# A change to a kernel

A Trainium2 kernel in Tile. Each change is traced through the code before it is run; then its result is given, and at the end why.

## The inputs

From the reference program:

~~~python
D_MODEL = 1024
BATCH = 1
SEQ = 256
DEPTH = 1
FOX_HEADS = 8
FOX_HEAD_DIM = 64
FOX_WIDTH = FOX_HEADS * FOX_HEAD_DIM
RET_HEADS = 4
RET_HEAD_DIM = 128
RET_WIDTH = RET_HEADS * RET_HEAD_DIM
MIX_WIDTH = FOX_WIDTH + RET_WIDTH
D_FF = 4 * D_MODEL
Q_BLOCK = 128
RET_CHUNK = 128
ROPE_BASE = 10000.0
EPS = 1e-6
N_MOD = 6
IN_COLS = 4 * FOX_WIDTH + FOX_HEADS + 4 * RET_WIDTH
DEPTH_2 = 2
NSA_HEADS = 8
NSA_KV_GROUPS = 2
NSA_HPG = NSA_HEADS // NSA_KV_GROUPS
NSA_HEAD_DIM = 64
NSA_WIDTH = NSA_HEADS * NSA_HEAD_DIM
NSA_KV_WIDTH = NSA_KV_GROUPS * NSA_HEAD_DIM
NSA_N_KV = 6
CMP_BLOCK = 32
CMP_STRIDE = 16
SEL_BLOCK = 64
SEL_TOP_N = 16
WINDOW = 512
NSA_QBLOCK = 64
POOL_WINDOWS = (2, 4, 8, 16)
POOL_GROUPS = len(POOL_WINDOWS)
POOL_WIDTH = D_MODEL - NSA_WIDTH
POOL_GROUP_DIM = POOL_WIDTH // POOL_GROUPS
A_IN = NSA_WIDTH + NSA_N_KV * NSA_KV_WIDTH + 3 * NSA_HEADS + POOL_WIDTH
GLA_HEADS = 4
GLA_KEY_WIDTH = D_MODEL // 2
GLA_VAL_WIDTH = D_MODEL
GLA_GATE_RANK = 16
def setup_inputs(seed=0):
    out = dict(first_inputs(seed))
    for name, value in second_inputs(seed + 1).items():
        if name != "x":
            out[name + "_2"] = value
    return out
def setup_inputs(seed=0):
    import zlib
    import numpy as np
    out = dict(_drawn_inputs(seed))
    spreads = {}
    factors = {'q_norm_gain': 8.0,
     'k_norm_gain': 8.0,
     'fox_out_gain': 8.0,
     'ret_out_gain': 7.239,
     'a_cmp_pos_2': 7.672,
     'a_cmp_b1_2': 54.69,
     'c_gate_b_2': 5.543}
    for name, (base, spread) in spreads.items():
        noise = np.random.default_rng([zlib.crc32(name.encode()), seed]).standard_normal(out[name].shape)
        drawn = base * np.exp(spread * noise) if base else spread * noise
        out[name] = __import__('jax').numpy.asarray(drawn.astype(out[name].dtype))
    for name, factor in factors.items():
        out[name] = (out[name] * factor).astype(out[name].dtype)
    return out
~~~

## The kernel

This version passes the check below. Parts that the changes do not touch are left out, as marked.

~~~python
import math
from functools import partial
from contextlib import ExitStack
from itertools import chain
import numpy as np
import concourse.bass as bass
import concourse.tile as tile
from concourse import mybir
from concourse._compat import with_exitstack
F32 = mybir.dt.float32
F32R = mybir.dt.float32r
BF16 = mybir.dt.bfloat16
U8 = mybir.dt.uint8
AF = mybir.ActivationFunctionType
ALU = mybir.AluOpType
AX = mybir.AxisListType
PSUM = bass.MemoryType.PSUM
P = 128
D = 1024
KT = 8
ALPHA = 4 ** 0.25
EPS = 1e-6
LN_EPS = 1e-5
NEG = -1e30
UNIT = 1088
T_AT = 8
NTS = 3
ENGINES = {mybir.EngineType.PE, mybir.EngineType.DVE, mybir.EngineType.Activation, mybir.EngineType.Pool}
C_ID, C_TRI, C_ONE, C_BTRI, C_SUF, C_MASK, C_GLA = (128 * i for i in range(7))
C_CMPA = 896
C_CMPM = C_CMPA + 32
C_END = C_CMPM + 32
V_C = 0
V_BADA = V_C + 8
V_GMIX = V_BADA + 16
V_GQ = V_GMIX + 8
V_GK = V_GQ + 1
V_BF = V_GK + 1
V_PSC = V_BF + 8
V_NG = V_PSC + 4
V_POS = V_NG + 8
V_B1 = V_POS + 32
V_END = V_B1 + 2
@with_exitstack
def net(ctx: ExitStack, tc: tile.TileContext, a: dict, out: bass.AP):
    nc = tc.nc
    nc.scalar.preload_act_table_set("natural_log_exp_and_others")
    one = ctx.enter_context(tc.tile_pool(name="one", bufs=1))
    wp = ctx.enter_context(tc.tile_pool(name="wp", bufs=1))
    sp = ctx.enter_context(tc.tile_pool(name="sp", bufs=1))
    ps = ctx.enter_context(tc.tile_pool(name="ps", bufs=1, space=PSUM))
    uid = [0]
    def nm(s):
        uid[0] += 1
        return f"{s}_{uid[0]}"
    class Scratch:
        def __init__(self, name, side="left"):
            self.guard = tc.tile_pool(name=name, bufs=1, side=side, reuse_waits="tile")
            self.pool = self.guard.__enter__()
        def __call__(self, tag, n, bufs, dt=F32, p=P):
            return self.pool.tile([P, n], dt, tag=tag, bufs=bufs, name=nm(tag))[:p]
        def close(self):
            self.guard.__exit__(None, None, None)
    def sm(n, s="sm", p=P):
        return sp.tile([P, 32], F32, tag="sm", bufs=24, name=nm(s))[:p, :n]
    def yt(s="y"):
        return sp.tile([P, 1024], F32, tag="y", bufs=2, name=nm(s))
    def natt(s="nat"):
        return sp.tile([P, 1024], F32, tag="nat", bufs=2, name=nm(s))
    def h32t():
        return sp.tile([P, 512], F32, tag="h32", bufs=2, name=nm("h32"))
    def xt(s="x"):
        return sp.tile([P, 1024], F32, tag="x", bufs=2, name=nm(s))
    def actT(s):
        return sp.tile([P, KT, 256], F32R, tag="actT", bufs=4, name=nm(s))
    def bank(tag):
        return lambda s="b": ps.tile([P, 512], F32, tag=tag, bufs=2, name=nm(s))
    bankA, bankO, bankL, bankT = (bank(t) for t in "AOLT")
    V, S, G, T = nc.vector, nc.scalar, nc.gpsimd, nc.tensor
    def tt(o, x, y, op, e=None):
        (e or V).tensor_tensor(o, x, y, op=op)
    def mm(o, l, r, start, stop):
        T.matmul(o, l, r, start=start, stop=stop)
    def mm3(o, lhs, rhs, start, stop):
        (lh, ll), (rh, rl) = lhs, rhs
        mm(o, lh, rl, start, False)
        mm(o, ll, rh, False, False)
        mm(o, lh, rh, False, stop)
    cst = one.tile([P, C_END], F32, name="cst")
    vec = one.tile([P, V_END], F32, name="vec")
    xs = [xt("x0"), xt("x1")]
    nc.sync.dma_start(vec, a["vec"])
    for t in range(2):
        nc.sync.dma_start(xs[t], a["x"][t * P:(t + 1) * P, :])
    nc.sync.dma_start(cst[:, :C_BTRI], a["cst"][:, :C_BTRI])
    ident = cst[:, C_ID:C_ID + P]
    tri = cst[:, C_TRI:C_TRI + P]
    ones = cst[:, C_ONE:C_ONE + P]
    identb = one.tile([P, P], BF16, name="identb")
    maskb = one.tile([P, P], BF16, name="maskb")
    glam = one.tile([P, P], U8, name="glam")
    def load(src, n, early=None):
        raw = wp.tile([P, UNIT], F32, tag="raw", bufs=3, name=nm("raw")) if early is None else early("er", UNIT, 6)
        nc.sync.dma_start(raw[:, :n], src)
        return raw[:, :n]
    def unit(src, n, e=None):
        return split(load(src, n), n, e)
    def wtile(n):
        hi = wp.tile([P, UNIT], F32R, tag="wh", bufs=6, name=nm("wh"))[:, :n]
        lo = wp.tile([P, UNIT], F32R, tag="wl", bufs=6, name=nm("wl"))[:, :n]
        return hi, lo
    def split(raw, n, e=None):
        hi, lo = wtile(n)
        S.copy(hi, raw)
        tt(lo, raw, hi.bitcast(F32), ALU.subtract, e)
        return hi, lo
    def rstd(v, n):
        y = sm(n, "rs")
        w = sm(n, "rw")
        S.activation(w, v, AF.Ln)
        S.activation(y, w, AF.Exp, scale=-0.5)
        if n == 1:
            V.tensor_scalar(w, y, y, v, op0=ALU.mult, op1=ALU.mult)
        else:
            tt(w, y, y, ALU.mult)
            tt(w, w, v, ALU.mult)
        V.tensor_scalar(w, w, -0.5, 1.5, op0=ALU.mult, op1=ALU.add)
        r = sm(n, "rr")
        tt(r, y, w, ALU.mult)
        return r
    def bc(v, n):
        return v.unsqueeze(2).to_broadcast([v.shape[0], v.shape[1], n])
    def g3(x, k):
        return x.rearrange("p (k n) -> p k n", k=k)
    def transposes(src, n=4):
        pt = bankT()
        for i in range(n):
            T.transpose(pt[:, i * P:(i + 1) * P], src[:, i * P:(i + 1) * P], ident)
        return pt
    def split_T(src, t, hi, lo, g=None, b=None, k0=0, nk=8):
        for h in range(nk // 4):
            pt = g3(transposes(src[:, h * 512:(h + 1) * 512]), 4)
            ks = slice(k0 + 4 * h, k0 + 4 * h + 4)
            ho, lo_ = hi[:, ks, t * P:(t + 1) * P], lo[:, ks, t * P:(t + 1) * P]
            if g is None:
                S.copy(ho, pt)
                tt(lo_, pt, ho.bitcast(F32), ALU.subtract)
                continue
            h32 = g3(h32t(), 4)
            tt(h32, pt, bc(g[:, ks], P), ALU.mult)
            if b is not None:
                tt(h32, h32, bc(b[:, ks], P), ALU.add)
            S.copy(ho, h32)
            tt(lo_, h32, ho.bitcast(F32), ALU.subtract)
    def pair(hi, lo, k, t):
        return hi[:, k, t * P:(t + 1) * P], lo[:, k, t * P:(t + 1) * P]
    class Units:
        def __init__(self, src, idx, ncol, nk):
            self.src, self.idx, self.ncol, self.nk, self.got, self.raw = src, idx, ncol, nk, {}, {}
        def load(self, u, early=None):
            self.raw[u] = load(self.src[self.idx + u, :, :self.nk * self.ncol], self.nk * self.ncol, early)
        def get(self, k, e=None):
            u = k // self.nk
            if u not in self.got:
                if u not in self.raw:
                    self.load(u)
                hi, lo = split(self.raw.pop(u), self.nk * self.ncol, e)
                self.got[u] = (g3(hi, self.nk), g3(lo, self.nk))
            hi, lo = self.got[u]
            return hi[:, k % self.nk], lo[:, k % self.nk]
    def proj_ts(h, us, t, bank=bankA):
        acc = bank("pj")
        for k in range(KT):
            mm3(acc[:, :us.ncol], pair(*h, k, t), us.get(k), k == 0, k == KT - 1)
        return acc
    def proj_steps(h, us, t, bank, use):
        acc = bank("pj")
        for k in range(KT):
            mm3(acc[:, :us.ncol], pair(*h, k, t), us.get(k), k == 0, k == KT - 1)
            if k == KT - 1:
                use(acc)
            yield us.ncol
    def proj_ws(h, src, idx, bank=bankA):
        acc = bank("pw")
        for j in range(2):
            hi, lo = unit(src[idx + j, :, :1024], 1024)
            hi, lo = g3(hi, KT), g3(lo, KT)
            o = acc[:, j * 256:(j + 1) * 256]
            for k in range(KT):
                mm(o, hi[:, k], h[1][:, k], k == 0, False)
                mm(o, lo[:, k], h[0][:, k], False, False)
                mm(o, hi[:, k], h[0][:, k], False, k == KT - 1)
        return g3(acc, 2)
    cs = one.tile([P, 8], F32, name="cs")
    e8 = sm(8)
    S.activation(e8, vec[:, V_C:V_C + 8], AF.Exp, scale=-1.0)
    V.tensor_scalar(e8, e8, 1.0, None, op0=ALU.add)
    r8 = sm(8)
    V.reciprocal(r8, e8)
    tt(cs, vec[:, V_C:V_C + 8], r8, ALU.mult)
    modb = one.tile([P, 16], F32, name="modb")
    for j in range(2):
        V.tensor_scalar(modb[:, j * 8:j * 8 + 8], vec[:, V_BADA + j * 8:V_BADA + j * 8 + 8], float(j), None, op0=ALU.add)
    modc = one.tile([P, 16], F32, name="modc")
    def rms_scale(x, t):
        junk = yt("sq")
        ss = sm(1)
        S.activation(junk, x, AF.Square, accum_out=ss)
        v = sm(1)
        V.tensor_scalar(v, ss, 1.0 / D, EPS, op0=ALU.mult, op1=ALU.add)
        return rstd(v, 1)
    p0 = Scratch("p0")
    hA = (actT("hAh"), actT("hAl"))
    ffw = p0("ffw", 64, 1)
    ffs = [p0(n, 64, 1, F32R) for n in ("ffh", "ffl")]
    accs, raws, ada, h32s, wraw, wts = {}, {}, {}, {}, {}, {}
    ffp = bankT("ffp")
    def ada_load(kb):
        raws[kb] = [p0("ra0", 1024, 6) for _ in range(2)]
        for i in range(2):
            nc.sync.dma_start(raws[kb][i], a["w_ada_m"][kb, i])
    def w_load(kb):
        wraw[kb] = (p0("wra", 1024, 3), p0("wrb", 512, 3))
        nc.sync.dma_start(wraw[kb][0], a["w_in_a"][kb, :, :1024])
        nc.sync.dma_start(wraw[kb][1], a["w_in_a"][kb, :, 1024:1536])
    def weights(kb):
        e = G if kb < KT - 1 else V
        ws = wts[kb] = []
        for raw, n in zip(wraw.pop(kb), (1024, 512)):
            hi, lo = wtile(n)
            S.copy(hi, raw)
            for c in range(0, n, 512):
                cs_ = slice(c, c + 512)
                tt(lo[:, cs_], raw[:, cs_], hi[:, cs_].bitcast(F32), ALU.subtract, e)
                ws.append((hi[:, cs_], lo[:, cs_]))
    def ada_fma(kb):
        accA = ada[kb] = p0("acc0", 256, 3)
        for k in range(KT):
            w = g3(raws[kb][k // 4], 4)[:, k % 4]
            if k == 0:
                V.tensor_scalar(accA, w, cs[:, 0:1], None, op0=ALU.mult)
            else:
                V.scalar_tensor_tensor(accA, w, cs[:, k:k + 1], accA, op0=ALU.mult, op1=ALU.add)
    def modulate(kb):
        accA = ada.pop(kb)
        pm = bankT("pm")
        for j in range(2):
            mm(pm[:, j:j + 1], accA[:, j * P:(j + 1) * P], ones[:, 0:1], True, True)
        for j in range(2):
            S.activation(modc[:, j * 8 + kb:j * 8 + kb + 1], pm[:, j:j + 1], AF.Identity,
                         bias=modb[:, j * 8 + kb:j * 8 + kb + 1])
        h32 = h32s[kb] = p0("h32k", 256, 2)
        for t in range(2):
            S.activation(h32[:, t * P:(t + 1) * P], xnT[t][:, kb * P:(kb + 1) * P], AF.Identity,
                         scale=modc[:, 8 + kb:9 + kb], bias=modc[:, kb:kb + 1])
        S.copy(hA[0][:, kb], h32)
    def low(kb):
        tt(hA[1][:, kb], h32s[kb], hA[0][:, kb].bitcast(F32), ALU.subtract)
    def project(kb):
        cols = wts.pop(kb)
        for c in range(3):
            for t in range(2):
                if kb == 0:
                    accs[t, c] = (bankA, bankO, bankL)[c]("acc")
                mm3(accs[t, c], pair(*hA, kb, t), cols[c], kb == 0, kb == KT - 1)
        fh, fl = (w[:, kb * 8:kb * 8 + 8] for w in ffs)
        mm(ffp[0:8, 0:256], fh, hA[1][:, kb], kb == 0, False)
        mm(ffp[0:8, 0:256], fl, hA[0][:, kb], False, False)
        mm(ffp[0:8, 0:256], fh, hA[0][:, kb], False, kb == KT - 1)
    ada_load(0)
    w_load(0)
    ada_load(1)
    w_load(1)
    ada_load(2)
    nc.sync.dma_start(ffw, a["w_ff"])
    xnT = [p0("xnT", 1024, 2) for _ in range(2)]
    def x_T(t, h, e):
        e(xnT[t][:, h * 512:(h + 1) * 512], transposes(xn[t][:, h * 512:(h + 1) * 512]))
    with tc.manual_schedule():
        rs = [rms_scale(xs[t], t) for t in range(2)]
        xn = [p0("xn", 1024, 2) for _ in range(2)]
        for t in range(2):
            S.activation(xn[t], xs[t], AF.Identity, scale=rs[t])
        x_T(0, 0, S.copy)
        x_T(0, 1, S.copy)
        ada_fma(0)
        weights(0)
        x_T(1, 0, S.copy)
        modulate(0)
        x_T(1, 1, V.tensor_copy)
        low(0)
        ada_fma(1)
        S.copy(ffs[0], ffw)
        tt(ffs[1], ffw, ffs[0].bitcast(F32), ALU.subtract, G)
        weights(1)
        for kb in range(KT):
            if kb + 3 < KT:
                ada_load(kb + 3)
            if kb + 2 < KT:
                w_load(kb + 2)
            if kb == 0:
                project(kb)
            if kb + 1 < KT:
                modulate(kb + 1)
            if kb > 0:
                project(kb)
            if kb + 2 < KT:
                ada_fma(kb + 2)
            if kb + 1 < KT:
                low(kb + 1)
            if kb + 2 < KT:
                weights(kb + 2)
    nc.sync.dma_start(cst[:, C_BTRI:], a["cst"][:, C_BTRI:])
    G.tensor_copy(identb, ident)
    G.tensor_copy(maskb, cst[:, C_MASK:C_MASK + P])
    G.tensor_copy(glam, cst[:, C_GLA:C_GLA + P])
    p0.close()
    p1 = Scratch("p1")
    def ada_vec(i, acc):
        for k in range(KT):
            raw = yt("rada")
            nc.sync.dma_start(raw, a["w_ada_r"][i, k])
            c = cs[:, k:k + 1]
            if k == 0:
                V.tensor_scalar(acc, raw, c, None, op0=ALU.mult)
            else:
                V.tensor_scalar(raw, raw, c, None, op0=ALU.mult)
                tt(acc, acc, raw, ALU.add, G)
            yield
    def mod_bc(j, g, plus=0.0):
        for h in range(2):
            hs = slice(h * 512, (h + 1) * 512)
            row = h32t()[0:1]
            nc.sync.dma_start(row, a["b_ada_r"][j:j + 1, hs])
            tt(g[0:1, hs], g[0:1, hs], row, ALU.add)
            pt = bankT("pg")
            mm(pt, ones, g[:, hs], True, True)
            S.activation(g[:, hs], pt, AF.Identity, bias=plus)
    def run(g):
        for _ in g:
            pass
    gq = one.tile([P, 1], F32, name="gq")
# ... lines 343 to 345 left out
    def fox_in(t):
# ... lines 347 to 360 left out
        S.activation(w, w, AF.Exp, scale=-1.0)
        S.activation(w, w, AF.Ln, bias=1.0)
        lf = one.tile([P, 8], F32, name=f"logf{t}")
        V.scalar_tensor_tensor(lf, z, 0.0, w, op0=ALU.min, op1=ALU.subtract)
        logf[t] = lf
        ss = sm(16)
        for j in range(2):
            sq = p1("sq", 512, 1)
            S.activation(g3(sq, 8), res[:, j, :, 0:64], AF.Square)
            V.tensor_reduce(ss[:, j * 8:j * 8 + 8], g3(sq, 8), axis=AX.X, op=ALU.add)
        v = sm(16)
        V.tensor_scalar(v, ss, 1.0 / 64, EPS, op0=ALU.mult, op1=ALU.add)
        r = rstd(v, 16)
        pc = bankT("cum")
# ... lines 375 to 393 left out
    def sigmoid(src, o):
        S.activation(o, src, AF.Exp, scale=-1.0)
        S.activation(o, o, AF.Ln, bias=1.0)
        S.activation(o, o, AF.Exp, scale=-1.0)
        return o
    def fox_core(t):
# ... lines 400 to 403 left out
        for b in range(8 // hb):
            lg = bankL("lg")
            lg4 = lg.rearrange("p (h k n) -> p h k n", h=hb, k=nk)
            for i in range(hb):
# ... lines 408 to 414 left out
            for i in range(hb):
                h = b * hb + i
                S.activation(g3(p, hb)[:, i], g3(lg, hb)[:, i], AF.Exp, bias=nmx[:, i:i + 1],
                             accum_out=rs[:, h:h + 1])
            pt = transposes(p)
            pT = p1("pT", 512, 2)
# ... lines 421 to 429 left out
        sq = p1("sq", 512, 1)
        S.activation(sq, o, AF.Square)
        ss = sm(8)
        V.tensor_reduce(ss, g3(sq, 8), axis=AX.X, op=ALU.add)
        tt(ss, ss, ri, ALU.mult)
        tt(ss, ss, ri, ALU.mult)
        V.tensor_scalar(ss, ss, 1.0 / 64, EPS, op0=ALU.mult, op1=ALU.add)
        r = rstd(ss, 8)
        tt(r, r, ri, ALU.mult)
        fo = p1("fo", 512, 2)
        tt(g3(fo, 8), g3(o, 8), bc(r, 64), ALU.mult)
        return fo
    def fox_out(t, fo, fog):
        tt(fo, fo, sigmoid(fog, p1("sig", 512, 1)), ALU.mult)
        split_T(fo, t, *mixed, g=gmix, k0=0, nk=4)
# ... lines 445 to 462 left out
    def ret_core(t):
        sts = []
        sbs = p1("aug", 1056, 2)
        for m in range(t + 1):
            st = bankL("st")
            for h in range(4):
                hs = slice(h * P, (h + 1) * P)
                mm(st[:, hs], rT[m, 1][:, hs], rT[t, 0][:, hs], True, True)
            sb = sbs[:, m * 512:(m + 1) * 512]
            tt(g3(sb, 4), g3(st, 4), g3(dec, 4)[:, :, (t - m) * P:(t - m + 1) * P], ALU.mult)
            sts.append(sb)
        o = bankO("ro")
        for h in range(4):
            hs = slice(h * P, (h + 1) * P)
            for m in range(t + 1):
                mm(o[:, hs], sts[m][:, hs], rv[m][:, hs], m == 0, m == t)
        return head_rms(o, 4, 1.0 / P, EPS, p1("sq", 512, 1), p1("ro", 512, 2))
    def head_rms(o, nh, inv, eps, sq, ro):
        S.activation(sq, o, AF.Square)
        ss = sm(nh)
        V.tensor_reduce(ss, g3(sq, nh), axis=AX.X, op=ALU.add)
        V.tensor_scalar(ss, ss, inv, eps, op0=ALU.mult, op1=ALU.add)
        r = rstd(ss, nh)
        tt(g3(ro, nh), g3(o, nh), bc(r, 512 // nh), ALU.mult)
        return ro
    def ret_out(t, ro, rg):
        s = sigmoid(rg, p1("sig", 512, 1))
        tt(s, s, rg, ALU.mult)
        tt(ro, ro, s, ALU.mult)
        split_T(ro, t, *mixed, g=gmix, k0=4, nk=4)
    for t in range(2):
        fox_in(t)
    grp = [Units(a["w_in_b"], 4 * i, 512, 2) for i in range(5)]
    for k in (0, 2):
        grp[0].get(k)
    gm = one.tile([P, 1024], F32, name="gm")
    run(ada_vec(0, gm))
    sfa, cfa = natt("sfa"), natt("cfa")
    run(ada_vec(1, sfa))
    run(ada_vec(2, cfa))
    fo, ro = {}, {}
    fo[0] = fox_core(0)
    for j in range(2):
        for t in range(2):
            ret_rope(t, j, proj_ts(hA, grp[j], t))
    fo[1] = fox_core(1)
    for t in range(2):
        acc = proj_ts(hA, grp[2], t)
        rv[t] = p1("rv", 512, 2)
        S.copy(rv[t], acc)
    for t in range(2):
        ro[t] = ret_core(t)
    for t in range(2):
        fox_out(t, fo[t], proj_ts(hA, grp[3], t, bankL))
    for t in range(2):
        ret_out(t, ro[t], proj_ts(hA, grp[4], t, bankL))
    class OutProj:
        def __init__(self, src, m):
            self.src, self.m, self.us, self.acc, self.did = src, m, {}, {}, {}
        def step(self, t, k, c):
            if t not in self.acc:
                self.acc[t] = [(bankA, bankO)[t]("wo") for _ in range(2)]
            if k not in self.us:
                self.us[k] = unit(self.src[k], 1024)
            hi, lo = self.us[k]
            did = self.did.setdefault((t, c), set())
            if k not in did:
                did.add(k)
                mm3(self.acc[t][c], pair(*self.m, k, t), (hi[:, HALF[c]], lo[:, HALF[c]]), len(did) == 1, len(did) == KT)
            return self.acc[t]
        def part(self, t, ks):
            for k in ks:
                for c in range(2):
                    self.step(t, k, c)
    def last_rows(ks):
        return [(k, c) for k in ks[:3] for c in range(2)] + [(k, c) for c in range(2) for k in ks[3:]]
    HALF = [slice(0, 512), slice(512, 1024)]
    def into_T(t, src, h):
        pts = [g3(transposes(src[:, HALF[c]]), 4) for c in range(2)]
        yield
        for c, pt in enumerate(pts):
            ho, lo = (x[:, 4 * c:4 * c + 4, t * P:(t + 1) * P] for x in h)
            S.copy(ho, pt)
            tt(lo, pt, ho.bitcast(F32), ALU.subtract)
    def handover(acc0, steps, chain_, us, work):
        V_, G_ = V, G
        units = [partial(u.get, k) for u in us for k in range(0, KT, u.nk)]
        done = [0]
        def work_to(n):
            while done[0] < n:
                c = next(work, None)
                if c is None:
                    return
                done[0] += c
        def steps_to(n):
            acc = None
            while len(steps) > 12 - n:
                acc = steps.pop(0)()
            return acc
        with tc.manual_schedule(engines=ENGINES):
            g = chain_(0, acc0)
            next(g)
            next(g)
            units[0](G_)
            acc1 = steps_to(4)
            next(g)
            units[1](G_)
            units[2](V_)
            steps_to(T_AT)
            next(g)
            run(g)
            units[3](G_)
            steps_to(max(9, T_AT))
            g = chain_(1, acc1)
            next(g)
            steps_to(12)
            next(g)
            units[4](G_)
            work_to(8 * 256)
            next(g)
            units[5](V_)
            work_to(16 * 256)
            next(g)
            run(g)
            work_to(1 << 30)
    def mlp(op, ks, chain_, w1a, w1b, w2, h, done, nxt=(), side=None):
        uT = {}
        pm = Scratch(nm("pm"))
        def preload(us):
            for u in us:
                for i in range(KT // u.nk):
                    u.load(i, pm)
        def relu2(o, src):
            r = pm("relu", 512, 2)[:, :src.shape[1]]
            S.activation(r, src, AF.Relu)
            tt(o, r, r, ALU.mult)
            return r
        ua = [Units(w1a, 2 * p, 256, 4) for p in range(NTS)]
        ur = {}
        def ts_pair(t, p):
            def use(acc):
                ur[t, p] = pm("ur", 256, 4)
                relu2(ur[t, p], acc[:, :256])
            return proj_steps(h, ua[p], t, bankL, use)
        def ts_T(t, p):
            if t == 0:
                uT[p] = (pm("uh", 512, 5, F32R), pm("ul", 512, 5, F32R))
            pt = g3(transposes(ur[t, p], 2)[:, :256], 2)
            ho, lo = (g3(x, 2)[:, :, t * P:(t + 1) * P] for x in uT[p])
            S.copy(ho, pt)
            tt(lo, pt, ho.bitcast(F32), ALU.subtract)
        preload(ua)
        for k, c in last_rows(ks):
            acc0 = op.step(0, k, c)
        handover(acc0, [partial(op.step, 1, k, c) for k, c in last_rows(ks)], chain_,
                 ua, chain(*(ts_pair(0, p) for p in range(NTS))))
        for p in range(NTS):
            ts_T(0, p)
            run(ts_pair(1, p))
        for p in range(NTS):
            ts_T(1, p)
        def m1(p):
            acc = proj_ws(h, w1b, 2 * (p - NTS), bankL)
            u = pm("u", 512, 2)
            r = relu2(u, acc.rearrange("p a n -> p (a n)"))
            uT[p] = (pm("uh", 512, 5, F32R), pm("ul", 512, 5, F32R))
            S.activation(uT[p][0], r, AF.Square)
            tt(uT[p][1], u, uT[p][0].bitcast(F32), ALU.subtract)
        ws = {}
        acc = {}
        def m2_step(t, f, c):
            p, j = divmod(f, 2)
            if f not in ws:
                ws[f] = unit(w2[f], 1024)
            hi, lo = ws[f]
            sl = slice(j * 256 + t * P, j * 256 + (t + 1) * P)
            if t not in acc:
                acc[t] = [(bankA, bankO)[t]("m2") for _ in range(2)]
            mm3(acc[t][c], (uT[p][0][:, sl], uT[p][1][:, sl]), (hi[:, HALF[c]], lo[:, HALF[c]]), f == 0, f == 31)
            return acc[t]
        def m2(f, t):
            for c in range(2):
                m2_step(t, f, c)
        for p in range(16):
            if p + 2 < 16 and p + 2 >= NTS:
                m1(p + 2)
            if p < 13:
                for t in range(2):
                    m2(2 * p, t)
                    m2(2 * p + 1, t)
            if side is not None:
                next(side, None)
        rows = last_rows(range(26, 32))
        preload(nxt)
        for f, c in rows:
            acc0 = m2_step(0, f, c)
        done(acc0, [partial(m2_step, 1, f, c) for f, c in rows])
        pm.close()
    hB = (actT("hBh"), actT("hBl"))
    def add_gated(x, banks, g, c):
        w = h32t()
        tt(w, banks[c], g[:, HALF[c]], ALU.mult)
        tt(x[:, HALF[c]], w, x[:, HALF[c]], ALU.add)
    op = OutProj(a["w_out"], mixed)
    for t in range(2):
        op.part(t, (0, 1))
    mod_bc(0, gm)
    mod_bc(1, sfa)
    mod_bc(2, cfa, 1.0)
    def chain_m1(t, banks):
        x, y, ss, v = xs[t], yt("y1"), sm(2), sm(1)
        for c in range(2):
            add_gated(x, banks, gm, c)
            S.activation(y[:, HALF[c]], x[:, HALF[c]], AF.Square, accum_out=ss[:, c:c + 1])
            if c == 0:
                yield
        V.tensor_scalar(v, ss[:, 0:1], ss[:, 1:2], 1.0 / D, op0=ALU.add, op1=ALU.mult)
        V.tensor_scalar(v, v, EPS, None, op0=ALU.add)
        yield
        for c in range(2):
            tt(y[:, HALF[c]], x[:, HALF[c]], cfa[:, HALF[c]], ALU.mult)
        r = rstd(v, 1)
        for c in range(2):
            V.scalar_tensor_tensor(y[:, HALF[c]], y[:, HALF[c]], r, sfa[:, HALF[c]], op0=ALU.mult, op1=ALU.add)
        yield
        yield from into_T(t, y, hB)
    p1.close()
    pgf = Scratch("pgf")
    gf = pgf("gf", 1024, 1)
    hC = (actT("hCh"), actT("hCl"))
    def gate_f():
        yield from ada_vec(3, gf)
        mod_bc(3, gf)
    def chain_m1o(t, banks):
        for c in range(2):
            add_gated(xs[t], banks, gf, c)
            yield
        yield
        yield from into_T(t, xs[t], hC)
    def ln_bc(i):
        r = []
        for j in range(2):
            x = natt()
            nc.sync.dma_start(x, a["ln_nat"][i + j].unsqueeze(0).to_broadcast([P, 1024]))
            r.append(x)
        return r
    def ln_chain(i, h=None, done=None):
        nat = ln_bc(i)
        def run_(t, banks):
            x, y, st, mv, v = xs[t], yt(), sm(12), sm(2), sm(1)
            for c in range(2):
                V.scalar_tensor_tensor(y[:, HALF[c]], x[:, HALF[c]], ALPHA, banks[c], op0=ALU.mult, op1=ALU.add)
                V.bn_stats(st[:, c * 6:c * 6 + 6], y[:, HALF[c]])
                if c == 0:
                    yield
            V.bn_aggr(mv, g3(st, 2))
            V.tensor_scalar(v, mv[:, 1:2], LN_EPS, None, op0=ALU.add)
            yield
            for c in range(2):
                V.scalar_tensor_tensor(y[:, HALF[c]], y[:, HALF[c]], mv[:, 0:1], nat[0][:, HALF[c]],
                                       op0=ALU.subtract, op1=ALU.mult)
            r = rstd(v, 1)
            for c in range(2):
                V.scalar_tensor_tensor(x[:, HALF[c]], y[:, HALF[c]], r, nat[1][:, HALF[c]], op0=ALU.mult, op1=ALU.add)
                if done is not None:
                    done(t, c, x)
            if h is not None:
                yield
                yield from into_T(t, x, h)
        return run_
    nsu = [Units(a["a_in_ts"], 2 * i, n, 4) for i, n in ((0, 256), (1, 268), (2, 268))]
    gat2 = one.tile([P, 48], F32, name="gat")
    gat = [gat2[:, 24 * t:24 * t + 24] for t in range(2)]
    vkv, un = {}, {}
    def nsa_in(i, t):
        def use(acc):
            if i == 0:
                vkv[t] = q2("vkv", 256, 2)
                S.copy(vkv[t], acc[:, :256])
            elif i == 1:
                un[t] = q2("un", 512, 2)
                S.activation(gat[t], acc[:, :24], AF.Exp, scale=-1.0)
                S.copy(un[t][:, 0:244], acc[:, 24:268])
            else:
                S.copy(un[t][:, 244:512], acc[:, :268])
        return proj_steps(hC, nsu[i], t, bankL, use)
    def m1_done(acc0, steps):
        handover(acc0, steps, chain_m1o, nsu,
                 chain(*(nsa_in(i, 0) for i in range(3))))
    q2 = Scratch("q2", "right")
    mlp(op, range(2, 8), chain_m1, a["m1a"], a["m1b"], a["m1o"], hB, m1_done, nsu, gate_f())
    pgf.close()
    p2 = Scratch("p2")
    mixB = (actT("nmh"), actT("nml"))
    for i in range(3):
        run(nsa_in(i, 1))
    V.tensor_scalar(gat2, gat2, 1.0, None, op0=ALU.add)
    V.reciprocal(gat2, gat2)
    cmpw = [p2("cw1", 1024, 2) for _ in range(2)]
    for j in range(2):
        nc.sync.dma_start(cmpw[j], a["cmp_w1"][j])
    cw2 = one.tile([64, P], F32, name="cw2")
    nc.sync.dma_start(cw2, a["cmp_w2"])
    acc = proj_ws(hC, a["a_in_ws"], 0)
    stk = p2("stk", 1024, 1).rearrange("p (k g n) -> p k g n", k=2, g=2)
    for g in range(2):
        src = acc[64 * g:64 * g + 64]
        S.copy(stk[0:64, :, g, :], src)
        V.tensor_copy(stk[64:128, :, g, 0:255], src[:, :, 1:256])
    acc = proj_ws(hC, a["a_in_ws"], 2)
    kTg = [p2("kTg", 512, 2) for _ in range(2)]
    for g in range(2):
        (S.copy if g == 0 else V.tensor_copy)(kTg[g][0:64], acc[64 * g:64 * g + 64].rearrange("p a n -> p (a n)"))
    blk = p2("blk", 1024, 1)[:, :960].rearrange("p (k l g i) -> p k l g i", k=2, l=16, g=2)
    for j in range(2):
        for g in range(2):
            s0 = stk[:, j, g, :]
            src = bass.AP(s0.tensor, s0.offset, [s0.ap[0], [2, 16], [16, 15]])
            tt(blk[:, j, :, g, :], src, bc(vec[:, V_POS + 16 * j:V_POS + 16 * j + 16], 15), ALU.add)
    ph = bankT("ph")
    for j in range(2):
        for l in range(16):
            mm(ph[0:64, j * 30:j * 30 + 30], cmpw[j][:, l * 64:(l + 1) * 64],
               blk[:, j, l].rearrange("p g i -> p (g i)"), l == 0, l == 15)
    hx, hw, hr = (p2("hx", 64, 3, p=64)[:, :60] for _ in range(3))
    for j in range(2):
        V.tensor_scalar(hx[:, j * 30:j * 30 + 30], ph[0:64, j * 30:j * 30 + 30],
                        vec[0:64, V_B1 + j:V_B1 + j + 1], None, op0=ALU.add)
    tt(hw, hx, hx, ALU.mult)
    V.tensor_scalar(hw, hw, 0.044715, 1.0, op0=ALU.mult, op1=ALU.add)
    tt(hw, hw, hx, ALU.mult)
    S.activation(hw, hw, AF.Exp, scale=-2.0 * math.sqrt(2.0 / math.pi))
    V.tensor_scalar(hw, hw, 1.0, None, op0=ALU.add)
    V.reciprocal(hr, hw)
    tt(hx, hx, hr, ALU.mult)
    pk = bankT("pk")
    mm(pk[0:64, 0:30], cw2[:, 0:64], hx[:, 0:30], True, True)
    for g in range(2):
        mm(pk[0:15, 64 + 64 * g:128 + 64 * g], hx[:, 30 + 15 * g:45 + 15 * g], cw2[:, 64:128], True, True)
    kcT = p2("kcT", 32, 1, p=64)[:, :30]
    V.tensor_copy(kcT, pk[0:64, 0:30])
    vcm = one.tile([15, P], F32, name="vcm")
    V.tensor_copy(vcm, pk[0:15, 64:192])
    qTn = [p2("qTn", 1024, 2) for _ in range(2)]
    def nsa_q(b):
        acc = proj_ws(hC, a["a_in_ws"], 4 + 2 * b)
        for t in range(2):
            for par in range(2):
                src = acc[64 * par:64 * par + 64, :, t * P:(t + 1) * P]
                dst = qTn[t][0:64].rearrange("p (h n) -> p h n", h=8)[:, 4 * b + par:4 * b + par + 3:2]
                if par == 0:
                    S.activation(dst, src, AF.Identity, scale=0.125)
                else:
                    V.tensor_scalar(dst, src, 0.125, None, op0=ALU.mult)
    gates = gat2.rearrange("p (t h b) -> p t h b", t=2, b=3)
    pcT = {}
    def nsa_cmp(g):
        sc = bankT("sc")
        sc3 = sc[:, 0:120].rearrange("p (m c) -> p m c", m=8)
        for t in range(2):
            for h in range(4):
                mm(sc3[:, 4 * t + h], qTn[t][0:64, (4 * g + h) * P:(4 * g + h + 1) * P], kcT[:, 15 * g:15 * g + 15],
                   True, True)
        def mask(c):
            return cst[:, c:c + 32].rearrange("p (t c) -> p t c", t=2)[:, :, None, 0:15].to_broadcast([P, 2, 4, 15])
        w = p2("cw", 120, 2)
        w3 = w.rearrange("p (m c) -> p m c", m=8)
        w4 = w.rearrange("p (t h c) -> p t h c", t=2, h=4)
        tt(w4, sc[:, 0:120].rearrange("p (t h c) -> p t h c", t=2, h=4), mask(C_CMPA), ALU.add)
        mx = sm(8)
        V.tensor_reduce(mx, w3, axis=AX.X, op=ALU.max)
        tt(w3, w3, bc(mx, 15), ALU.subtract)
        S.activation(w, w, AF.Exp)
        tt(w4, w4, mask(C_CMPM), ALU.mult)
        fc = sm(8)
        V.tensor_reduce(fc, w3, axis=AX.X, op=ALU.add)
# ... lines 839 to 842 left out
        for t in range(2):
# ... lines 844 to 847 left out
            S.copy(pcT[g, t][0:15], pt[0:15])
    no, lbank = {}, [bankL, bankL, bankO] * 4
    def nsa_core(t, g):
        nk = t + 1
# ... lines 852 to 857 left out
        for i in range(0, 4, 2 // nk):
# ... lines 859 to 872 left out
            for q in range(nb):
                S.activation(g3(p, nb)[:, q], g3(lg, nb)[:, q], AF.Exp, bias=nm_[:, q:q + 1],
                             accum_out=rs[:, q:q + 1])
            f = sm(4)
            V.reciprocal(f[:, :nb], rs[:, :nb])
# ... lines 878 to 890 left out
        if g == 1:
            ho, lo = (m[:, 0:4, t * P:(t + 1) * P] for m in mixB)
            src = g3(no[t], 4)
            S.copy(ho, src)
            tt(lo, src, ho.bitcast(F32), ALU.subtract)
    nsa_q(0)
    nsa_cmp(0)
# ... lines 898 to 906 left out
    for g in range(4):
        gs = slice(g * P, (g + 1) * P)
        pr = bankA("pr")
        mm(pr[:, 0:P], un[0][:, gs], poA[:, g * 256:g * 256 + P], True, True)
        mm(pr[:, P:256], un[0][:, gs], poA[:, g * 256 + P:g * 256 + 256], True, False)
        mm(pr[:, P:256], un[1][:, gs], poB[:, gs], False, True)
        rT_ = p2("prT", 256, 2)
        V.tensor_copy(rT_, pr[:, :256])
        py = bankA("py")
        mm(py[:, :256], pw[:, gs], rT_, True, True)
        sc_ = vec[:, V_PSC + g:V_PSC + g + 1]
# ... lines 918 to 932 left out
    def gla_v(i, t):
        c0, n, o = ((0, 256, 16), (256, 512, 0), (768, 256, 0))[i]
        def use(acc):
            if i == 0:
                vt[t] = q3("vt", 1024, 2)
                av[t] = sm(16)
                S.copy(av[t], acc[:, 0:16])
            S.copy(vt[t][:, c0:c0 + n], acc[:, o:o + n])
        return proj_steps(hE, gv_u[i], t, bankL, use)
    def m2_done(acc0, steps):
        handover(acc0, steps, ln_chain(2, hE), gv_u[:2], chain(*(gla_v(i, 0) for i in range(2))))
# ... lines 944 to 949 left out
    def gla_a(t):
# ... lines 951 to 959 left out
        S.activation(w, w, AF.Exp, scale=-1.0)
        S.activation(w, w, AF.Ln, bias=1.0)
        V.scalar_tensor_tensor(w, z, 0.0, w, op0=ALU.min, op1=ALU.subtract)
        loga[t] = w
        pb = bankL("gb")
        for h in range(4):
            hs = slice(h * P, (h + 1) * P)
# ... lines 967 to 969 left out
        S.activation(Ei[t], pb, AF.Exp, scale=-1.0)
# ... lines 971 to 986 left out
    for b in range(2):
        acc = proj_ws(hE, a["c_in_k"], 2 * b)
        for t in range(2):
            src = acc[:, :, t * P:(t + 1) * P]
# ... lines 991 to 993 left out
        S.copy(g3(kT0, 4)[:, 2 * b:2 * b + 2], acc[:, :, 0:P])
    sf = bankL("sf")
    mm(sf, cst[:, C_SUF:C_SUF + P], loga[0], True, True)
    sfe = p3("sfe", 512, 1)
# ... lines 998 to 1007 left out
    for b in range(2):
        acc = proj_ws(hE, a["c_in_q"], 2 * b)
        for t in range(2):
            hs = slice(2 * b, 2 * b + 2)
# ... lines 1012 to 1014 left out
    def gla_core(t):
        pa = bankL("att")
        po = bankT("off")
        for h in range(4):
# ... lines 1019 to 1022 left out
        at = p3("at", 512, 2)
# ... lines 1024 to 1058 left out
    def store(t, c, x):
        nc.sync.dma_start(out[t * P:(t + 1) * P, HALF[c]], x[:, HALF[c]])
    def m3_done(acc0, steps):
        ch = ln_chain(6, done=store)
        run(ch(0, acc0))
        for f in steps:
            acc1 = f()
        run(ch(1, acc1))
    mlp(op, range(2, 8), ln_chain(4, hF), a["m3a"], a["m3b"], a["m3o"], hF, m3_done)
def _constants():
# ... lines 1069 to 1074 left out
    same = (j[:, None] // 64) == (j[None, :] // 64)
# ... lines 1076 to 1091 left out
    A = np.zeros((4, 256, 256))
# ... lines 1093 to 1096 left out
    AT = A.transpose(2, 0, 1)
    pool = np.concatenate([AT[:P].reshape(P, 1024), AT[P:, :, P:].reshape(P, 512)], 1)
    return c, rope.astype(f), dec.reshape(P, 1024).astype(f), pool.astype(f)
def _arrays(i):
    f = np.float32
    A = np.ascontiguousarray
    i = {k: np.asarray(v) for k, v in i.items()}
    c, rope, dec, pool = _constants()
    def cols(v, n):
        return v.reshape(n, P).T
    def ts(w, nk):
        n = w.shape[1]
        return w.reshape(KT // nk, nk, P, n).transpose(0, 2, 1, 3).reshape(KT // nk, P, nk * n)
    def ws(w):
        n = w.shape[1] // P
        return w.reshape(KT, P, n, P).transpose(2, 1, 0, 3).reshape(n, P, 1024)
    def pad(us):
        m = max(u.shape[2] for u in us)
        return np.concatenate([np.pad(u, ((0, 0), (0, 0), (0, m - u.shape[2]))) for u in us], 0)
# ... lines 1116 to 1126 left out
    v[:, V_NG:V_NG + 8] = np.tile(cols(i["c_norm_g_2"][0], 2), (1, 4))
# ... lines 1128 to 1140 left out
    r = {
# ... lines 1142 to 1149 left out
        "a_in_ts": pad([ts(np.concatenate([kv[:, 3], kv[:, 5]], 1), 4), ts(gu[:, :268], 4), ts(gu[:, 268:], 4)]),
        "a_in_ws": ws(np.concatenate([kv[:, 0], kv[:, 1], kv[:, 2], kv[:, 4], aw[:, :512]], 1)),
        "cmp_w1": i["a_cmp_w1_2"][0].reshape(2, 16, P, 64).transpose(0, 2, 1, 3).reshape(2, P, 1024),
        "cmp_w2": i["a_cmp_w2_2"][0].transpose(1, 0, 2).reshape(64, P),
# ... lines 1154 to 1158 left out
        "c_in_v2": ts(cw[:, 1792:2048], 4),
        "c_in_k": ws(cw[:, 512:1024]), "c_in_q": ws(cw[:, 0:512]),
        "c_in_r": np.concatenate([ts(cw[:, 2048:2560], 2), ts(cw[:, 2560:3072], 2)], 0),
        "c_out": i["c_w_out_2"][0].reshape(KT, P, D),
    }
    for n, (w1, w2) in enumerate(((i["w_mlp_in"][0], i["w_mlp_out"][0]),
                                  (i["mlp_w1_2"][0], i["mlp_w2_2"][0]),
                                  (i["mlp_w1_2"][1], i["mlp_w2_2"][1]))):
        c = 256 * NTS
        r[f"m{n + 1}a"] = np.concatenate([ts(w1[:, p:p + 256], 4) for p in range(0, c, 256)], 0)
        r[f"m{n + 1}b"] = ws(w1[:, c:])
        r[f"m{n + 1}o"] = w2.reshape(32, P, D)
    return {k: A(x.astype(f, copy=False)) for k, x in r.items()}
def kernel(**inputs):
# ... lines 1173 to 1176 left out
    for name, x in _arrays(inputs).items():
        arrays[f"in_{name}_dram"] = x
        aps[name] = nc.dram_tensor(f"in_{name}_dram", x.shape, F32, kind="ExternalInput").ap()
    out = nc.dram_tensor("out_0_dram", (256, D), F32, kind="ExternalOutput").ap()
# ... lines 1181 to 1185 left out
~~~

## The check

Each version is built for the chip and then run in the instruction-level simulator with its race detector on. The run must end, and the outputs must be finite and agree with the reference within bounds. A version can fail by a data race, a semaphore race, a deadlock, NaN or inf, wrong values, a read of memory that it has not written, or a refusal by the build. The simulator fills memory that was never written with NaN and refuses most reads of bytes that still belong to an earlier tile. Tile gives a tile its slot at its first write; tiles of one tag take their slots in the order in which the code first writes them, while other ready work may be reordered; a deadlock over slots is found when the kernel is built.

## Change 1, to the kernel above

~~~diff
--- before.py
+++ after.py
@@ -103,8 +103,8 @@
         raw = wp.tile([P, UNIT], F32, tag="raw", bufs=3, name=nm("raw")) if early is None else early("er", UNIT, 6)
         nc.sync.dma_start(raw[:, :n], src)
         return raw[:, :n]
-    def unit(src, n, e=None):
-        return split(load(src, n), n, e)
+    def unit(src, n, e=None, early=None):
+        return split(load(src, n, early), n, e)
     def wtile(n):
         hi = wp.tile([P, UNIT], F32R, tag="wh", bufs=6, name=nm("wh"))[:, :n]
         lo = wp.tile([P, UNIT], F32R, tag="wl", bufs=6, name=nm("wl"))[:, :n]
@@ -180,10 +180,10 @@
             if k == KT - 1:
                 use(acc)
             yield us.ncol
-    def proj_ws(h, src, idx, bank=bankA):
+    def proj_ws(h, src, idx, bank=bankA, early=None):
         acc = bank("pw")
         for j in range(2):
-            hi, lo = unit(src[idx + j, :, :1024], 1024)
+            hi, lo = unit(src[idx + j, :, :1024], 1024, early=early)
             hi, lo = g3(hi, KT), g3(lo, KT)
             o = acc[:, j * 256:(j + 1) * 256]
             for k in range(KT):
@@ -622,7 +622,7 @@
         for p in range(NTS):
             ts_T(1, p)
         def m1(p):
-            acc = proj_ws(h, w1b, 2 * (p - NTS), bankL)
+            acc = proj_ws(h, w1b, 2 * (p - NTS), bankL, pm)
             u = pm("u", 512, 2)
             r = relu2(u, acc.rearrange("p a n -> p (a n)"))
             uT[p] = (pm("uh", 512, 5, F32R), pm("ul", 512, 5, F32R))
@@ -633,7 +633,7 @@
         def m2_step(t, f, c):
             p, j = divmod(f, 2)
             if f not in ws:
-                ws[f] = unit(w2[f], 1024)
+                ws[f] = unit(w2[f], 1024, early=pm)
             hi, lo = ws[f]
             sl = slice(j * 256 + t * P, j * 256 + (t + 1) * P)
             if t not in acc:
@@ -663,6 +663,7 @@
         w = h32t()
         tt(w, banks[c], g[:, HALF[c]], ALU.mult)
         tt(x[:, HALF[c]], w, x[:, HALF[c]], ALU.add)
+        return w
     op = OutProj(a["w_out"], mixed)
     for t in range(2):
         op.part(t, (0, 1))
@@ -672,15 +673,14 @@
     def chain_m1(t, banks):
         x, y, ss, v = xs[t], yt("y1"), sm(2), sm(1)
         for c in range(2):
-            add_gated(x, banks, gm, c)
-            S.activation(y[:, HALF[c]], x[:, HALF[c]], AF.Square, accum_out=ss[:, c:c + 1])
+            w = add_gated(x, banks, gm, c)
+            S.activation(w, x[:, HALF[c]], AF.Square, accum_out=ss[:, c:c + 1])
+            tt(y[:, HALF[c]], x[:, HALF[c]], cfa[:, HALF[c]], ALU.mult)
             if c == 0:
                 yield
         V.tensor_scalar(v, ss[:, 0:1], ss[:, 1:2], 1.0 / D, op0=ALU.add, op1=ALU.mult)
         V.tensor_scalar(v, v, EPS, None, op0=ALU.add)
         yield
-        for c in range(2):
-            tt(y[:, HALF[c]], x[:, HALF[c]], cfa[:, HALF[c]], ALU.mult)
         r = rstd(v, 1)
         for c in range(2):
             V.scalar_tensor_tensor(y[:, HALF[c]], y[:, HALF[c]], r, sfa[:, HALF[c]], op0=ALU.mult, op1=ALU.add)
~~~

### Trace

1. Hunks in order.
 - `unit` gains `early=None` and passes it to `load`. With `early` set, the raw tile comes from `early("er", UNIT, 6)` instead of `wp` tag `raw` (3 bufs).
 - `proj_ws` gains `early` and forwards it to `unit` for both `j`.
 - `m1(p)` passes `pm`, giving two `er` tiles per call.
 - `m2_step` uses `unit(w2[f], 1024, early=pm)`, giving one `er` tile per `f`.
 - `add_gated` returns its h32 tile `w`; the other caller, `chain_m1o`, ignores it.
 - `chain_m1` squares into `w` instead of `y`, and the multiply by `cfa` moves before the first yield, per half.

2. `chain_m1`, new operands. `w` comes from `h32t()`, [P, 512] F32; `x[:, HALF[c]]` is [P, 512]; the ACT output and the input agree in shape. `w` was last read by `tt(x..., w, x...)` on V, so the Square that overwrites it must wait for that V read. It already waits for `x`, written by the same instruction, and Tile tracks both accesses. The full width of `w` is written and nobody reads it later. The statistic in `ss[:, c:c + 1]` does not depend on the junk target. Closed.

3. `chain_m1`, the moved multiply. Is `cfa` ready before the first yield? `mod_bc(2, cfa, 1.0)` is called before `chain_m1` is even defined, and it writes both halves of `cfa` through `S.activation(g[:, hs], pt, ...)`. `x[:, HALF[c]]` is final after `add_gated` for that `c`. Previously the Square wrote `y` and the multiply overwrote it; now `y` is first written by the multiply. The later `scalar_tensor_tensor(y, y, r, sfa)` reads x·cfa as before. The values are unchanged.

4. h32 slots. The tag has 2 bufs. Each half takes one h32 tile, and its last access is now the Square on ACT. The third tile needs the first one's Square done, and that Square needs only `x` half 0. In `handover` for t = 0 the two Squares are issued before `units[0](G_)`, so nothing behind them in ACT order is needed to run them. No cycle here.

5. Space. `er` already exists in every `mlp`, because `preload(ua)` allocates it with the same size and the same 6 bufs. No slot is added, so the sum does not grow.

6. `er` trips in the first `mlp`. `preload(ua)`: `ua` has NTS = 3 Units with nk = 4, and `for i in range(KT // u.nk)` gives 2 loads each, so er #1 to #6 fill all six slots. Next come `op.step(0, k, c)` rows, whose `unit(self.src[k], 1024)` passes no `early`, so they use `raw`. `handover` then calls `units[0]` to `units[5]`, each of which splits one er tile, and all six are released. Good at this end.

7. Middle trips. p = 0 and p + 2 = 2 is below NTS, so no `m1`; `m2(0,0)` starts `ws[0]` with er #7, `ws[1]` with #8. p = 1 runs `m1(3)` with two er tiles, then f = 2 and 3. Each is split right after its load by `S.copy(hi, raw)` and the subtract on V, so a slot comes back as the split finishes. The ring turns without trouble through p = 12, where f = 24 and 25 are loaded. `m1` has finished at p + 2 = 15. So up to here every er tile is released by work that stands next to its load.

8. The end of `mlp`. The code reads
 `rows = last_rows(range(26, 32))`, `preload(nxt)`, `for f, c in rows: acc0 = m2_step(0, f, c)`, then `done(...)`.
 In the first `mlp`, `nxt` is `nsu`: three Units, nk = 4, so `preload(nxt)` makes 6 er tiles. `load` for them performs only the DMA; the split happens in `Units.get` through `self.raw.pop(u)`. Those six occupy all six slots.
 Next, `m2_step(0, 26, 0)` finds `26 not in ws`, since the loop `if p < 13` stopped at f = 25, and calls `unit(w2[26], 1024, early=pm)`. That is a seventh er tile. Question: what frees a slot for it?

9. Who reads the six `nsu` tiles? Only `Units.get`. Its first call on `nsu` is `units[0](G_)` in `handover`, entered from `done(acc0, ...)`, after all the t = 0 rows. No `get` on `nsu` comes earlier: `nsa_in` generators are created lazily and run as `work` in `handover`.
 Could the scheduler hoist the split of `nsu[0]` ahead of f = 26? `split` takes `wtile(n)`, whose tiles have tags `wh` and `wl`. In code order the `wh` tile of w2[26] is first written before the `wh` tile of `units[0]`, and tiles of one tag are first written in the order in which the code writes them. So the `S.copy` of `units[0]` must come after the `S.copy` of w2[26]. That copy reads the raw tile of w2[26], whose DMA needs an er slot, which needs the split of an `nsu` tile. The cycle is closed:
 er #(w2[26]) waits for release of an `nsu` er tile; that release waits for `units[0]`; `units[0]` waits in `wh` order for w2[26]'s split; that split waits for the er #(w2[26]).

10. Could the er order differ, with w2[26] ahead of an `nsu` load? The same tag rule fixes `nsu` first, because `preload(nxt)` is written first. Before the change, w2[26] used the `raw` tag with 3 slots of its own, so the six early tiles could sit waiting. That independence is what the diff removes.

11. Other mlps. The second also ends in a `handover`, over `gv_u[:2]`, but its `mlp` call is in omitted lines, so its `nxt` is not judged. The last has no `nxt`, so `preload(nxt)` is empty and its er ring turns freely. The first `mlp` suffices.

12. Weighing. The `chain_m1` edits close cleanly. The er tag is exhausted by six parked tiles whose only readers come after the seventh allocation, on every schedule that keeps tag order. The builder should find this slot cycle before any simulation, so no race or value fault can be met first. Forecast: a deadlock over `er` slots at build.

Verdict before the run: it deadlocks (chance of passing: 3 in 100).

### Result

The version deadlocked.

~~~text
DeadlockException: Deadlock detected!
Tile raw_783_4007 (needed by I-4008, InstDMACopy from kernel.py::104) is waiting for a slot of tag 'raw' of pool 'wp' (bufs=3); all of that tag's slots are held by raw_772_3911, raw_775_3941, raw_780_3977.
Tile nat_1278_6605 (needed by I-6606, InstDMACopy from kernel.py::706) is waiting for a slot of tag 'nat' of pool 'sp' (bufs=2); all of that tag's slots are held by nat_948_4740, nat_949_4742.
Tile er_719_3558 (needed by I-3559, InstDMACopy from kernel.py::104) is waiting for a slot of tag 'er' of pool 'pm_389' (bufs=6); all of that tag's slots are held by er_713_3546, er_714_3548, er_715_3550, er_716_3552, er_717_3554, er_718_3556.
If the tiles on a line above must be live at the same time, raise bufs= for their tag or give some of them another tag.
  line 1181, in kernel: with tile.TileContext(nc) as tc:
~~~

## Trying a fix

Steps 8 and 9 found this: er_719 (I-3559) is w2[26], and the holders er_713 to er_718 are the six nsu tiles of preload(nxt). The raw and nat lines name later tiles, likely blocked behind it. A repair must give tail rows other slots whenever nxt is parked.

~~~diff
--- before.py
+++ after.py
@@ -634,5 +634,5 @@
             p, j = divmod(f, 2)
             if f not in ws:
-                ws[f] = unit(w2[f], 1024, early=pm)
+                ws[f] = unit(w2[f], 1024, early=pm if f < 26 or not nxt else None)
             hi, lo = ws[f]
             sl = slice(j * 256 + t * P, j * 256 + (t + 1) * P)
~~~

Rows 26 to 31 again load through raw when nxt is non-empty, so their splits no longer need a parked er slot; the six nsu loads wait only for earlier splits. The m1 loads, rows 0 to 25 and the last mlp keep er, and no space is added. The remaining risk is a fault hidden later, in the left-out second mlp call or in the manually ordered chain_m1; both look closed. Chance of passing: 91 in 100.

The patched version passed the check.

The run confirms that the wait over `er` slots is gone and no second fault shows; it was not run on a chip. The patch cures the fault, giving up the `er` slots for rows 26 to 31 wherever `nxt` is non-empty. "A repair must give tail rows other slots" is false: `preload(nxt)` could instead follow the row loop. What the second `mlp` receives was a guess at left-out lines.

## Why change 1 failed

The case turns on the stated rule that tiles of one tag are first written in the order in which the code writes them. It holds twice: the parked `nsu` loads stay ahead of w2[26] in `er`, and the split of w2[26] stays ahead of theirs in `wh`. Before the change `m2_step` drew on `raw`, a separate tag of three slots, so parked tiles blocked nothing.

On a chip. The build stops while the instructions are being ordered, so no program exists and nothing reaches a chip.

The trace in hindsight. Steps 8 and 9 decided it and hold. One line of step 1 is wrong, without bearing on the result: only half 0 of the multiply by `cfa` moves before the first yield, while half 1 runs between the first and the second. The last line of step 7 is too wide: it fits the `er` tiles from the seventh on, while the first six, loaded by `preload(ua)`, are split only in `handover`, after the `op.step` rows. This does not bear on the result either. Step 11 left the second `mlp` unjudged because its call is left out; the result does not settle what its `nxt` holds. Step 9's ordering of `wh` tiles is not named by the message, which shows only the `er`, `raw` and `nat` tags, so that link rests on the code and the stated rule. The clean finding of steps 2 to 4 on `chain_m1` is supported by the patched version, which leaves those lines alone and passes.

To carry over. When loads are moved onto a tag that also holds prefetched tiles, count the tiles parked in code order before the first reader that frees one; if they fill `bufs` and a further load precedes that reader, check whether the reader depends on that load.
